# A change to a kernel

A Trainium2 kernel in raw Bass. Each change is traced through the code before it is run; then its result is given, and at the end why.

## The inputs

From the reference program:

~~~python
D_MODEL = 1024
BATCH = 1
SEQ = 1024
DEPTH = 2
GRID_W = 64
CTX_LEN = 256
HEAD_DIM = 64
GROUP_HEADS = 4
GROUP_WIDTH = GROUP_HEADS * HEAD_DIM
N_MIXERS = 4
MIX_WIDTH = N_MIXERS * GROUP_WIDTH
KV_HEADS = 2
KV_GROUPS = GROUP_HEADS // KV_HEADS
KV_WIDTH = KV_HEADS * HEAD_DIM
GDN_CONV = 3
GDN_CHUNK = 64
HGRN_CHUNK = 16
Q_BLOCK = 128
WINDOW = 128
ROPE_THETA = 10000.0
D_FF = 2816
FFN_CONV = 3
N_MOD = 6
EPS = 1e-6
NEG = -1e30
F32 = jnp.float32
IN_SIZES = (
    3 * GROUP_WIDTH,
    GROUP_WIDTH,
    2 * GROUP_HEADS,
    2 * GROUP_HEADS,
    GROUP_WIDTH,
    2 * KV_WIDTH,
    GROUP_WIDTH,
    2 * KV_WIDTH,
    GROUP_WIDTH,
    2 * GROUP_WIDTH,
    GROUP_WIDTH,
    GROUP_WIDTH,
)
IN_WIDTH = sum(IN_SIZES)
kernel_name = 'hybrid_parallel_heads_dit_block'
_drawn_inputs = setup_inputs
def setup_inputs(seed: int = 0) -> dict:
    key = jax.random.key(seed)
    ks = jax.random.split(key, 25)
    def normal(k, shape, scale):
        return jax.random.normal(k, shape, F32) * scale
    def gain(k, shape):
        return 1.0 + 0.05 * jax.random.normal(k, shape, F32)
    dt = jnp.exp(jax.random.uniform(ks[14], (DEPTH, 2, GROUP_HEADS), F32, math.log(1e-3), math.log(1e-1)))
    return {
        'x': normal(ks[0], (BATCH, SEQ, D_MODEL), 1.0),
        'c': normal(ks[1], (BATCH, D_MODEL), 1.0),
        'ctx': normal(ks[2], (BATCH, CTX_LEN, D_MODEL), 1.0),
        'c_ctx': normal(ks[3], (D_MODEL,), 1.0),
        'ada_w': normal(ks[4], (DEPTH, D_MODEL, N_MOD * D_MODEL), D_MODEL ** -0.5),
        'ada_b': normal(ks[5], (DEPTH, N_MOD * D_MODEL), 0.02),
        'norm_pre_mix': gain(ks[6], (DEPTH, D_MODEL)),
        'norm_post_mix': gain(ks[7], (DEPTH, D_MODEL)),
        'norm_pre_ffn': gain(ks[8], (DEPTH, D_MODEL)),
        'norm_post_ffn': gain(ks[9], (DEPTH, D_MODEL)),
        'w_in': normal(ks[10], (DEPTH, D_MODEL, IN_WIDTH), D_MODEL ** -0.5),
        'w_out': normal(ks[11], (DEPTH, MIX_WIDTH, D_MODEL), MIX_WIDTH ** -0.5),
        'gdn_conv_w': normal(ks[12], (DEPTH, GDN_CONV, 3 * GROUP_WIDTH), GDN_CONV ** -0.5),
        'gdn_a_log': jnp.log(jax.random.uniform(ks[13], (DEPTH, 2, GROUP_HEADS), F32, 1.0, 16.0)),
        'gdn_dt_bias': dt + jnp.log(-jnp.expm1(-dt)),
        'gdn_norm': gain(ks[15], (DEPTH, HEAD_DIM)),
        'attn_q_norm': gain(ks[16], (DEPTH, HEAD_DIM)),
        'attn_k_norm': gain(ks[17], (DEPTH, HEAD_DIM)),
        'swa_sink': normal(ks[18], (DEPTH, GROUP_HEADS), 0.5),
        'hgrn_lb_raw': normal(ks[19], (DEPTH, 2, GROUP_WIDTH), 0.5),
        'hgrn_norm': gain(ks[20], (DEPTH, HEAD_DIM)),
        'ffn_w_up': normal(ks[21], (DEPTH, D_MODEL, 2 * D_FF), D_MODEL ** -0.5),
        'ffn_conv_w': normal(ks[22], (DEPTH, FFN_CONV, 2 * D_FF), FFN_CONV ** -0.5),
        'ffn_conv_b': normal(ks[23], (DEPTH, 2 * D_FF), 0.02),
        'ffn_w_down': normal(ks[24], (DEPTH, D_FF, D_MODEL), D_FF ** -0.5),
    }
def setup_inputs(seed=0):
    import zlib
    import numpy as np
    out = dict(_drawn_inputs(seed))
    spreads = {}
    factors = {'gdn_norm': 2.953,
     'attn_q_norm': 8.0,
     'attn_k_norm': 8.0,
     'swa_sink': 59.076,
     'hgrn_lb_raw': 7.213,
     'hgrn_norm': 2.904,
     'ffn_conv_b': 4.096}
    for name, (base, spread) in spreads.items():
        noise = np.random.default_rng([zlib.crc32(name.encode()), seed]).standard_normal(out[name].shape)
        drawn = base * np.exp(spread * noise) if base else spread * noise
        out[name] = jnp.asarray(drawn.astype(out[name].dtype))
    for name, factor in factors.items():
        out[name] = (out[name] * factor).astype(out[name].dtype)
    return out
~~~

## The kernel

This version passes the check below. Parts that the changes do not touch are left out, as marked.

~~~python
from contextlib import ExitStack
import numpy as np
import concourse.bass as bass
from concourse import mybir
ALU = mybir.AluOpType
ACT = mybir.ActivationFunctionType
F32 = mybir.dt.float32
F32R = mybir.dt.float32r
U32 = mybir.dt.uint32
BF16 = mybir.dt.bfloat16
AX_X = mybir.AxisListType.X
P = 128
D_MODEL = 1024
SEQ = 1024
# ... lines 15 to 19 left out
KD = D_MODEL // P
NT = T // P
D_FF = 2816
KF = D_FF // P
FG = 2
N_FG = KF // FG
# ... lines 26 to 38 left out
V_GCONV = V_POST_FFN + KD
# ... lines 40 to 48 left out
V_SINK = V_LB + DEPTH * 4
# ... lines 50 to 63 left out
PAIRS = 6
# ... lines 65 to 104 left out
class Chip:
# ... lines 106 to 114 left out
    def sb(self, stack, name, shape, dt=F32, side=None):
        return stack.enter_context(self.nc.sbuf_tensor(f"{name}_{self.count}", shape, dt, side=side))
    def twin(self, stack, name, shape):
        whole = self.sb(stack, name, shape)
        offset = self.nc.sbuf_base - 4 * int(np.prod(shape[1:]))
        return whole, self.nc.alloc_sbuf_tensor_at(f"{name}_rest_{self.count}", shape, F32R, offset=offset)
    def banks(self, stack, name, n):
        return stack.enter_context(self.nc.psum_tensor(f"{name}_{self.count}", [P, n * 512], F32))
    def sem(self, stack, name):
        return stack.enter_context(self.nc.semaphore(f"{name}_{self.count}"))
# ... lines 125 to 144 left out
        self.sem, self.base = sem, 0
    def at(self, n):
        return self.base + n
# ... lines 148 to 219 left out
    act.activation(out, sums, ACT.Ln, scale=1.0 / width, bias=k.eps[:, 0:1]).then_inc(own, 1)
    act.wait_ge(own, 1)
    act.sem_inc(own, -1)
    act.activation(out, out, ACT.Exp, scale=-0.5).then_inc(own, 1)
# ... lines 224 to 226 left out
    def __init__(self, k, st, n, m_shift, m_scale, sq, acc, r, ps, spill=None, ada=None):
        self.k, self.n, self.m_shift, self.m_scale = k, n, m_shift, m_scale
        self.sq, self.acc, self.r, self.ps, self.spill, self.ada = sq, acc, r, ps, spill, ada
# ... lines 230 to 277 left out
        k, n, acc, r, own = self.k, self.n, self.acc, self.r, self.own_v
# ... lines 279 to 337 left out
        for lo, w in SEGS:
# ... lines 339 to 342 left out
def split_products(pe, ps, w, rhs, n_k, n, ready=None):
    for t in range(n_k):
        if ready is not None:
            pe.wait_ge(ready[t % 2], 1)
            pe.sem_inc(ready[t % 2], -1)
        for i, (a, b) in enumerate(((0, 0), (1, 0), (0, 1))):
            for lo, width in SEGS:
                if lo < n:
                    mm = pe.matmul(ps[:, lo:lo + width], w[a][:, t, :], rhs[b][:, t, lo:lo + width],
                                   start=(t == 0 and i == 0), stop=(t == n_k - 1 and i == 2))
    return mm
# ... lines 354 to 356 left out
        raw, w_lo = k.twin(st, "w_raw", [P, 2, KD, P])
        out = k.sb(st, "rows", [P, 2, T])
        sq, acc = k.sb(st, "sq", [P, 2, T]), k.sb(st, "acc", [P, T])
        ps = [k.banks(st, f"ps{s}", 3) for s in range(2)]
        w_in, w_free, hi_dve, w_pe = (k.sems(st, s, 2) for s in ("w_in", "w_free", "hi_dve", "w_pe"))
        ps_full, ps_free = k.sems(st, "ps_full", 2), k.sems(st, "ps_free", 2)
# ... lines 363 to 508 left out
def residual_phase(k, y, x, n, m_gate, reload=None):
    with k.phase() as st:
# ... lines 511 to 513 left out
        ps = k.banks(st, "ps", 3)
# ... lines 515 to 605 left out
def rows_phase(k, jobs, trig=None):
    with k.phase() as st:
        raw = k.sb(st, "raw", [P, 2, T])
# ... lines 609 to 611 left out
        ps = [k.banks(st, f"ps{s}", 3) for s in range(2)]
# ... lines 613 to 626 left out
        def scalar_front(act, s, job):
            act.wait_ge(raw_in[s], 16)
            act.sem_inc(raw_in[s], -16)
            if job.taps is not None:
                act.activation(job.dest, raw[:, s, :], ACT.Copy,
                               scale=k.vec(V_GCONV + 6 + job.taps)).then_inc(own_a, 1)
# ... lines 633 to 652 left out
        def scalar_back(act, s, job):
            if job.width is not None:
# ... lines 655 to 658 left out
                act.activation(r[:, s, :], ps[s][:, 0:T], ACT.Sqrt, scale=1.0 / job.width,
                               bias=k.eps[:, 0:1]).then_inc(own_a, 1)
# ... lines 661 to 772 left out
def gate_phase(k, pairs, oT_tile, z_tile, gain_col, n):
    with k.phase() as st:
# ... lines 775 to 777 left out
        ps = [k.banks(st, f"ps{s}", 3) for s in range(2)]
# ... lines 779 to 888 left out
def gdn_rows_phase(k, qkv):
    with k.phase() as st:
        raw = k.sb(st, "raw", [P, 3, T])
        sq = k.sb(st, "sq", [P, 2, T])
        ps = [k.banks(st, f"ps{s}", 3) for s in range(2)]
# ... lines 894 to 971 left out
def gdn_mixer_phase(k, qkv, bg_rows, out, with_ctx):
    with k.phase() as st:
# ... lines 974 to 984 left out
        last = [bg_rows[:, 2 * P * d:2 * P * (d + 1)].rearrange("q (r a f) -> q r a f", r=2, a=2) for d in range(2)]
# ... lines 986 to 994 left out
        after = k.sb(st, "after", [P, 2, NT, H])
# ... lines 996 to 1071 left out
        with k.nc.Block() as block:
            @block.tensor
            def _(pe):
                def prologue():
# ... lines 1076 to 1079 left out
                    for n in range(batches):
# ... lines 1081 to 1091 left out
                        else:
                            src = 4 if n < 10 else 2
# ... lines 1094 to 1116 left out
                def sums(f):
# ... lines 1118 to 1377 left out
            def _(act):
# ... lines 1379 to 1441 left out
                def key_solve(i):
# ... lines 1443 to 1447 left out
                    act.activation(wtn[:, :, :, :].rearrange("q d a t -> q (d a t)"), DT[:, :], ACT.Copy,
                                   scale=-1.0).then_inc(w_copied.sem, 1)
# ... lines 1450 to 1727 left out
def hgrn_mixer_phase(k, o, with_ctx):
    with k.phase() as st:
# ... lines 1730 to 1732 left out
        raw = k.sb(st, "raw", [P, 2, T])
# ... lines 1734 to 1813 left out
        with k.nc.Block() as block:
# ... lines 1815 to 1828 left out
            def _(act):
# ... lines 1830 to 1846 left out
                def gather(a, l):
                    for g in both:
                        first = 10 * g
# ... lines 1850 to 1860 left out
                def widest(a):
                    for g, (c0, w) in enumerate(groups):
                        wait_products(act, a, PAIRS - 1, g)
                        wait_read(act, "lv", a, PAIRS - 2, g)
                        src = place_of("lv", a, PAIRS - 1, g)[:, :].rearrange("q (p y) -> q p y", p=2)[:, :, 0:w * HD]\
                            .rearrange("q p (c m) -> q p c m", m=HD)
                        for r in both:
                            for x in both:
                                keys = slice(HD * r + 32 * x, HD * r + 32 * x + 32)
                                cols = slice(32 * (1 - x), 32 * (1 - x) + 32)
# ... lines 1871 to 1896 left out
            def _(dve):
# ... lines 1898 to 1922 left out
                def scale_queries(a, l, g):
                    first, last = 10 * g, min(10 * g + 10, 2 * blocks)
# ... lines 1925 to 1963 left out
                def output(a):
                    for g, (c0, w) in enumerate(groups):
                        dve.wait_ge(out_done.sem, out_done.at(2 * a + g + 1))
                        place = o[:, a, c0 * P:(c0 + w) * P].rearrange("q (c r m) -> q r c m", r=2, m=HD)
                        src = place_of("out", a, g)[:, :].rearrange("q (r y) -> q r y", r=2)[:, :, 0:w * HD]\
# ... lines 1969 to 2010 left out
            def _(pool):
                def scale(a, l, g):
                    first, last = 10 * g, 10 * g + 10
# ... lines 2014 to 2160 left out
def attention_rows_phase(k, tiles, normed, table, QA, QB, KA, KB, VO):
    with k.phase() as st:
        rot = k.sb(st, "rot", [P, 2, SEQ])
        ps = [k.banks(st, f"ps{s}", 3) for s in range(2)]
        ps_rot = k.banks(st, "ps_rot", 2)
        raw = [k.oT[:, i, :] for i in (0, 1, 4, 5)]
# ... lines 2167 to 2180 left out
        with k.nc.Block() as block:
# ... lines 2182 to 2229 left out
            def _(dve):
# ... lines 2231 to 2244 left out
                for g in range(2):
                    dve.tensor_tensor(KA[far_rows[g], g, :], raw[0][own_rows[g], :],
                                      KA[own_rows[g], g, :].bitcast(F32), ALU.subtract).then_inc(lo_dve.sem, 1)
                rope(2)
                for x in range(2):
                    dve.wait_ge(hi_done.sem, hi_done.at(3 + 2 * x))
                    dve.tensor_tensor(QB[own_rows[0], x, :], raw[1 + x][own_rows[0], :],
                                      QA[own_rows[0], x, :].bitcast(F32), ALU.subtract).then_inc(lo_dve.sem, 1)
                dve.wait_ge(lo_dve.sem, lo_dve.at(4))
            @block.gpsimd
            def _(pool):
# ... lines 2256 to 2267 left out
                for j in range(3):
                    pool.wait_ge(rot_done.sem, rot_done.at(j + 1))
                    pool.tensor_tensor(raw[j][:, 0:SEQ], raw[j][:, 0:SEQ], cos, ALU.mult).then_inc(cos_done.sem, 1)
                pool.wait_ge(cos_done.sem, cos_done.at(3))
                for x in range(2):
                    pool.wait_ge(hi_done.sem, hi_done.at(4 + 2 * x))
                    pool.tensor_tensor(QB[own_rows[1], 2 + x, :], raw[1 + x][own_rows[1], :],
                                       QA[own_rows[1], 2 + x, :].bitcast(F32), ALU.subtract).then_inc(lo_pool.sem, 1)
                pool.wait_ge(lo_pool.sem, lo_pool.at(2))
            @block.tensor
            def _(pe):
                def sums(j):
# ... lines 2280 to 2320 left out
        self.g, self.heads, self.first, self.width = g, heads, first, width
# ... lines 2322 to 2354 left out
def attention_phase(k, QA, QB, KA, KB, VO, oT_tile, window, table, with_ctx):
    with k.phase() as st:
# ... lines 2357 to 2372 left out
        scale = HD ** -0.5
# ... lines 2374 to 2391 left out
        with k.nc.Block() as block:
            @block.tensor
            def _(pe):
# ... lines 2395 to 2420 left out
                def products(n, i):
# ... lines 2422 to 2426 left out
                    for key, h, q, w, at, out, bands in blocks[n].units[i]:
                        cols = slice(key * P, (key + 1) * P)
# ... lines 2429 to 2467 left out
            def _(act):
# ... lines 2469 to 2476 left out
                def rows(n):
# ... lines 2478 to 2483 left out
                    if window:
                        if n >= 3:
                            act.wait_ge(den_done.sem, den_done.at(n - 2))
                        for e, h in enumerate(b.heads):
                            at = slice(e * b.width, (e + 1) * b.width)
                            ins = act.activation(sinks[HD:P, n % 3, at], mrow[o:o + HD, at], ACT.Exp,
                                                 scale=scale, bias=k.vecs[o:o + HD, V_SINK + h:V_SINK + h + 1])
# ... lines 2491 to 2508 left out
            def _(dve):
# ... lines 2510 to 2526 left out
                def rows(n):
# ... lines 2528 to 2533 left out
                    dve.tensor_tensor(place, mrow[o + 32:o + HD, 0:512].rearrange("p (a f) -> p a f", f=b.width),
                                      place.bitcast(F32), ALU.subtract).then_inc(mlo_done.sem, 1)
                def output(n):
                    b = blocks[n]
                    dve.wait_ge(pv_done.sem, pv_done.at(first_unit[n + 1]))
                    if window:
                        dve.wait_ge(sink_done.sem, sink_done.at(n + 1))
                        dve.tensor_tensor(share[:, n % 2, :], outs[n % 2][HD:P, 0:512], sinks[HD:P, n % 3, :],
                                          ALU.add).then_inc(den_done.sem, 1)
# ... lines 2543 to 2598 left out
class Refresh:
    def __init__(self, k, segs, orders, m_gate, m_shift, m_scale, y, sq1, sq2, acc1, acc2, r1, r2, sums):
        self.k, self.segs, self.orders = k, segs, orders
        self.m_gate, self.m_shift, self.m_scale = m_gate, m_shift, m_scale
        self.y, self.sq1, self.sq2, self.acc1, self.acc2, self.r1, self.r2, self.sums = (
            y, sq1, sq2, acc1, acc2, r1, r2, sums)
# ... lines 2605 to 2610 left out
    def mod(self, m, s, t):
        c = 1 if self.segs[s][0] >= SEQ else 0
        return self.k.mods[:, m * KD + t, c:c + 1]
    def cols(self, s):
        lo, w = self.segs[s]
        return slice(lo, lo + w)
    def square1(self, act, s, p, src):
# ... lines 2618 to 2627 left out
        act.activation(into, src, ACT.Square).then_inc(sq1_done.sem, 1)
    def add1(self, dve, s, p):
# ... lines 2630 to 2632 left out
        if p:
# ... lines 2634 to 2636 left out
            dve.tensor_tensor(acc, acc, self.sq1[:, p % 2, 0:w], ALU.add).then_inc(acc1_done.sem, 1)
# ... lines 2638 to 2653 left out
    def exp1(self, act, s):
# ... lines 2655 to 2657 left out
        act.activation(self.r1[:, 0:w], self.r1[:, 0:w], ACT.Exp, scale=-0.5).then_inc(r1_done.sem, 1)
# ... lines 2659 to 2665 left out
    def add_x(self, dve, s, p):
# ... lines 2667 to 2670 left out
        dve.tensor_tensor(x, x, self.y(s, t), ALU.add).then_inc(x_added.sem, 1)
    def square2(self, act, s, p):
        w, t = self.segs[s][1], self.orders[s][p]
# ... lines 2674 to 2683 left out
        act.activation(into, self.k.xT[:, t, self.cols(s)], ACT.Square).then_inc(sq2_done.sem, 1)
    def add2(self, dve, s, p):
        w = self.segs[s][1]
        sq2_done, acc2_done = self.mark("sq2_done"), self.mark("acc2_done")
        dve.wait_ge(sq2_done.sem, sq2_done.at(8 * s + p + 1))
        if p:
            if p > 1:
                dve.wait_ge(acc2_done.sem, acc2_done.at(7 * s + p - 1))
            dve.tensor_tensor(self.acc2[:, 0:w], self.acc2[:, 0:w], self.sq2[:, p % 2, 0:w], ALU.add)\
                .then_inc(acc2_done.sem, 1)
    def sum2(self, pe, s):
        w = self.segs[s][1]
        acc2_done, sum2_done, ln2_done = self.mark("acc2_done"), self.mark("sum2_done"), self.mark("ln2_done")
        pe.wait_ge(acc2_done.sem, acc2_done.at(7 * s + 7))
        if s:
# ... lines 2699 to 2717 stand in the diff
        if s >= 2:
            self.ln2(act, s - 2)
        if s >= 1:
            self.exp1(act, s - 1)
# ... lines 2722 to 2732 stand in the diff
        act.wait_ge(h_done.sem, h_done.at(8 * s + t + 1))
        act.activation(self.k.hi[:, t, self.cols(s)], self.k.h[:, t, self.cols(s)], ACT.Identity,
                       bias=self.mod(self.m_shift, s, t)).then_inc(hi_done.sem, 1)
    def lower(self, dve, s, t):
        hi_done, lo_done = self.mark("hi_done"), self.mark("lo_done")
        dve.wait_ge(hi_done.sem, hi_done.at(8 * s + t + 1))
        dve.scalar_tensor_tensor(self.k.lo[:, t, self.cols(s)], self.k.h[:, t, self.cols(s)],
                                 self.mod(self.m_shift, s, t), self.k.hi[:, t, self.cols(s)].bitcast(F32),
                                 ALU.add, ALU.subtract).then_inc(lo_done.sem, 1)
    def close(self):
        n = len(self.segs)
        for name in self.names:
            per = {"acc1_done": 7, "acc2_done": 7, "sum1_done": 1, "ln1_done": 1, "r1_done": 1, "sum2_done": 1,
                   "ln2_done": 1, "r2_done": 1}.get(name, 8)
            self.k.mark(name).base += per * n
def segment_products(pe, place, w, rhs, cols, n_k, wait=None):
    for t in range(n_k):
        if wait is not None:
            wait(t)
        for i, (a, b) in enumerate(((0, 0), (1, 0), (0, 1))):
            mm = pe.matmul(place, w[a][:, t, :], rhs[b][:, t, cols],
                           start=(t == 0 and i == 0), stop=(t == n_k - 1 and i == 2))
    return mm
def mix_out_ffn_phase(k, a, layer, n):
    with k.phase() as st:
        f = k.xT
        segs = [(0, 512)] + [(lo, 256) for lo in range(512, n, 256)]
        last = len(segs) - 1
        tiles = range(KD)
        orders = [list(tiles) if s % 2 == 0 else list(reversed(tiles)) for s in range(last + 1)]
        wu_hi = k.sb(st, "wu_hi", [P, 2, KD, P], F32R)
        wu_raw, wu_lo = k.twin(st, "wu_raw", [P, 2, KD, P])
        wd_hi = k.sb(st, "wd_hi", [P, FG, D_MODEL], F32R)
        wd_raw, wd_lo = k.twin(st, "wd_raw", [P, FG, D_MODEL])
        g_hi, at_g = k.sb(st, "g_hi", [P, 2, FG, T], F32R), k.nc.sbuf_base
        at_g -= 4 * 2 * FG * T
        g_whole, g_lo = k.twin(st, "g_whole", [P, 2, FG, T])
# ... lines 2770 to 2776 stand in the diff
        w_more, more_raw = over("w_more", [P, KD, P], at_g + 24576, F32R), over("more_raw", [P, KD, P], at_g + 28672)
        more_lo = over("more_lo", [P, KD, P], at_g + 28672, F32R)
        sq1, sq2 = over("sq1", [P, 2, 512], at_g + 32768), over("sq2", [P, 2, 512], at_g + 36864)
        acc1, acc2 = over("acc1", [P, 2, 512], at_y), over("acc2", [P, 512], at_y + 4096)
        r1, r2 = over("r1", [P, 512], at_y + 6144), over("r2", [P, 512], at_y + 8192)
        by_tile = "p (t m) -> p t m"
        w_raw, w_hi, w_lo = ([u[:, 1]] + [d[:, q, :].rearrange(by_tile, m=P) for q in range(2)] + [m[:, :, :]]
                             for u, d, m in ((wu_raw, wd_raw, more_raw), (wu_hi, wd_hi, w_more), (wu_lo, wd_lo, more_lo)))
        if last % 2:
            w_raw, w_hi, w_lo = w_raw[::-1], w_hi[::-1], w_lo[::-1]
        instances = [(s, p, orders[s][p]) for s in range(last + 1) for p in tiles]
# ... lines 2788 to 2799 left out
        ref = Refresh(k, segs, orders, 2, 3, 4, lambda s, t: mixed[s % 2][:, t, 0:segs[s][1]],
                      sq1, sq2, acc1, acc2, r1, r2, sums)
        sq1_done, x_added, lo_done = k.mark("sq1_done"), k.mark("x_added"), k.mark("lo_done")
        wu_in, wu_free, wu_pool, wu_pe = (k.sems(st, s, 2) for s in ("wu_in", "wu_free", "wu_pool", "wu_pe"))
        wd_in, wd_free, wd_pool, wd_pe = (k.sems(st, s, 2) for s in ("wd_in", "wd_free", "wd_pool", "wd_pe"))
        up_act, down_dve, ps_free, centre_dve, y_free = (
            k.sems(st, s, 2) for s in ("up_act", "down_dve", "ps_free", "centre_dve", "y_free"))
# ... lines 2807 to 2813 stand in the diff
            return ps[i % 2][:, at:at + w]
        def cols(s):
            lo, w = segs[s]
            return slice(lo, lo + w)
        def nth_in(j):
            return len([m for m in range(j + 1) if loads[m][0] % 4 == loads[j][0] % 4])
        def load_up(sp, j, u, s):
            sp.wait_ge(wu_free[s], 1)
            sp.sem_inc(wu_free[s], -1)
            sp.dma_start(wu_raw[:, s], a["w_up"][layer, s * KF + j * FG + u]).then_inc(wu_in[s], 16)
        def load_down(sp, j):
            for u in range(FG):
# ... lines 2826 to 2831 stand in the diff
            for s in range(2):
                load_up(sp, j, 1, s)
            if not last:
                for s in range(2):
                    load_up(sp, j + 1, 0, s)
        def tensor_first_up(pe):
            pe.wait_ge(evicted.sem, evicted.at(end))
            for g, (lo, w) in enumerate(segs):
                if g == last - 1:
                    ref.sum2(pe, last)
                for s in range(2):
                    if g == 0:
                        pe.wait_ge(wu_pe[s], 1)
                        pe.sem_inc(wu_pe[s], -1)
                        pe.wait_ge(ps_free[s], 1)
                        pe.sem_inc(ps_free[s], -1)
                    mm = segment_products(pe, ps[s][:, lo:lo + w], (wu_hi[:, s], wu_lo[:, s]), (k.hi, k.lo), cols(g), KD,
                                          lambda t: pe.wait_ge(lo_done.sem, lo_done.at(8 * g + t + 1)))
                    if g == len(segs) - 1:
# ... lines 2851 to 2853 left out
        def tensor_tile(pe, s):
            pe.wait_ge(wu_pe[s], 1)
            pe.sem_inc(wu_pe[s], -1)
            pe.wait_ge(ps_free[s], 1)
            pe.sem_inc(ps_free[s], -1)
            split_products(pe, ps[s], (wu_hi[:, s], wu_lo[:, s]), (k.hi, k.lo), KD, n).then_inc(up_act[s], 1)
        def tensor_up(pe):
# ... lines 2861 to 2867 stand in the diff
            pe.wait_ge(g_pe, FG)
# ... lines 2869 to 2878 stand in the diff
            act.activation(wu_hi[:, s], wu_raw[:, s], ACT.Copy).then_inc(own["act"], 1)
# ... lines 2880 to 2890 stand in the diff
        def centre(act, j, u, s):
            act.wait_ge(up_act[s], 1)
            act.sem_inc(up_act[s], -1)
            act.sem_inc(wu_free[s], 1)
            act.wait_ge(y_free[s], 1)
            act.sem_inc(y_free[s], -1)
            act.activation(k.taps[:, s, 0:4], k.vecs[:, bass.ds(V_FCONV + s * KF + j * FG + u, 4, 2 * KF)],
                           ACT.Copy).then_inc(own["act"], 1)
            act.wait_ge(own["act"], 1)
            act.sem_inc(own["act"], -1)
            act.activation(y[:, s, 0:n], ps[s][:, 0:n], ACT.Identity, scale=k.taps[:, s, 1:2],
                           bias=k.taps[:, s, 3:4]).then_inc(own["act"], 1)
# ... lines 2903 to 2905 left out
        def scalar_group(act, j, parity, first=False, last=False):
            for u in range(FG):
# ... lines 2908 to 2920 left out
                if u == 0 and not first:
                    round_down(act)
                act.wait_ge(whole_act, 1)
                act.sem_inc(whole_act, -1)
                act.activation(g_hi[:, parity, u, 0:n], g_whole[:, parity, u, 0:n], ACT.Copy).then_inc(own["act"], 1)
# ... lines 2926 to 2928 left out
        def vector_up(dve):
            for u in range(FG):
                for s in range(2):
                    dve.wait_ge(centre_dve[s], 1)
                    dve.sem_inc(centre_dve[s], -1)
                    for lo, hi in parts:
                        dve.scalar_tensor_tensor(y[:, s, lo + 1:hi], ps[s][:, lo:hi - 1],
                                                 k.taps[:, s, 0:1], y[:, s, lo + 1:hi],
                                                 ALU.mult, ALU.add).then_inc(own["dve"], 1)
                        dve.wait_ge(own["dve"], 1)
                        dve.sem_inc(own["dve"], -1)
                        dve.scalar_tensor_tensor(y[:, s, lo:hi - 1], ps[s][:, lo + 1:hi],
                                                 k.taps[:, s, 2:3], y[:, s, lo:hi - 1],
                                                 ALU.mult, ALU.add).then_inc(own["dve"], 1)
                        dve.wait_ge(own["dve"], 1)
# ... lines 2944 to 2963 stand in the diff
            pool.sem_inc(wu_pool[s], -1)
            pool.tensor_tensor(wu_lo[:, s], wu_raw[:, s], wu_hi[:, s].bitcast(F32), ALU.subtract)\
                .then_inc(own["pool"], 1)
# ... lines 2967 to 2977 stand in the diff
                pool.sem_inc(wd_pe[u], 1)
        def pool_group(pool, parity, first=False, last=False):
            for u in range(FG):
# ... lines 2981 to 2987 left out
                pool.tensor_tensor(g_whole[:, parity, u, 0:n], y[:, 0, 0:n], y[:, 1, 0:n], ALU.mult)\
# ... lines 2989 to 2994 left out
                if u == 0 and not first:
                    rest_down(pool)
                pool.wait_ge(hi_pool, 1)
                pool.sem_inc(hi_pool, -1)
                pool.tensor_tensor(g_lo[:, parity, u, 0:n], g_whole[:, parity, u, 0:n],
                                   g_hi[:, parity, u, 0:n].bitcast(F32), ALU.subtract).then_inc(own["pool"], 1)
# ... lines 3001 to 3003 left out
        with k.nc.Block() as block:
            @block.sync
            def _(sp):
                def spill(s):
                    sp.wait_ge(x_added.sem, x_added.at(8 * s + 8))
                    sp.dma_start(k.x_dram[:, :, cols(s)], k.xT[:, :, cols(s)]).then_inc(spilled.sem, 16)
                for j, (t, before) in enumerate(loads):
# ... lines 3011 to 3014 left out
                    sp.dma_start(w_raw[t % 4], a["w_out"][layer, t]).then_inc(w_in[t % 4].sem, 16)
                    if j == 5:
                        sp.dma_start(wu_raw[:, 0], a["w_up"][layer, 0]).then_inc(wu_in[0], 16)
                sp.wait_ge(out_done.sem, out_done.at(end - 3))
                sp.dma_start(wu_raw[:, 1], a["w_up"][layer, KF]).then_inc(wu_in[1], 16)
# ... lines 3020 to 3022 left out
                sync_group(sp, 0, first=True)
                with sp.Fori(0, N_FG // 2 - 1) as i:
                    for b in range(2):
# ... lines 3026 to 3032 stand in the diff
                    pe.wait_ge(w_lo_done.sem, w_lo_done.at(load_of[i] + 1))
                    if i >= 4:
                        pe.wait_ge(sq1_done.sem, sq1_done.at(i - 3))
                    def halves(u):
                        pe.wait_ge(o_lo_done.sem, o_lo_done.at(8 * s + u + 1))
                    segment_products(pe, place_of(i), (w_hi[t % 4], w_lo[t % 4]), (k.hi, k.o_lo), cols(s), KD,
                                     halves if p == 0 else None).then_inc(out_done.sem, 1)
                    if s >= 2 and p == 0:
                        ref.sum2(pe, s - 2)
                    if s and p == 0:
                        ref.sum1(pe, s - 1)
                ref.sum2(pe, last - 1)
                ref.sum1(pe, last)
                tensor_first_up(pe)
                with pe.Fori(0, N_FG // 2) as i:
# ... lines 3048 to 3054 stand in the diff
                    act.activation(k.hi[:, t, cols(s)], k.oT[:, t, cols(s)], ACT.Copy).then_inc(o_hi_done.sem, 1)
                def evict(i):
                    s, p, t = instances[i]
# ... lines 3058 to 3060 left out
                    act.activation(mixed[s % 2][:, t, 0:segs[s][1]], place_of(i), ACT.Copy).then_inc(evicted.sem, 1)
                    ref.square1(act, s, p, place_of(i))
                for t in tiles:
# ... lines 3064 to 3073 stand in the diff
                                ref.upper(act, s - 2, u)
                    if s < last:
                        round_o(s + 1, p)
# ... lines 3077 to 3085 stand in the diff
                with act.Fori(0, N_FG // 2 - 1) as i:
                    for b in range(2):
# ... lines 3088 to 3097 stand in the diff
                    dve.wait_ge(o_hi_done.sem, o_hi_done.at(8 * s + t + 1))
                    dve.tensor_tensor(k.o_lo[:, t, cols(s)], k.oT[:, t, cols(s)], k.hi[:, t, cols(s)].bitcast(F32),
                                      ALU.subtract).then_inc(o_lo_done.sem, 1)
                def rest_w(j):
                    q = loads[j][0] % 4
                    dve.wait_ge(w_hi_done.sem, w_hi_done.at(j + 1))
                    dve.tensor_tensor(w_lo[q], w_raw[q], w_hi[q].bitcast(F32), ALU.subtract).then_inc(w_lo_done.sem, 1)
                for s in range(2):
                    dve.sem_inc(ps_free[s], 1)
                    dve.sem_inc(wd_free[s], 1)
                for t in tiles:
                    rest_o(0, t)
                    if t in (1, 3, 5):
                        rest_w(t // 2)
                for i, (s, p, t) in enumerate(instances):
# ... lines 3113 to 3123 stand in the diff
                            for u in group:
                                ref.add_x(dve, s - 1, u)
# ... lines 3126 to 3136 stand in the diff
                dve.wait_ge(evicted.sem, evicted.at(end))
                dve.wait_ge(out_done.sem, out_done.at(end))
# ... lines 3139 to 3156 stand in the diff
                vector_down(dve, first=True)
                vector_up(dve)
                vector_down(dve)
                with dve.Fori(0, N_FG // 2 - 1) as i:
# ... lines 3161 to 3167 stand in the diff
                    dve.wait_ge(wd_free[s], 1)
                    dve.sem_inc(wd_free[s], -1)
            @block.gpsimd
            def _(pool):
                for s in range(2):
                    pool.sem_inc(y_free[s], 1)
                def weights(j):
# ... lines 3175 to 3177 left out
                def first_up(s):
                    pool.wait_ge(wu_in[s], 16)
                    pool.sem_inc(wu_in[s], -16)
                    pool.tensor_copy(wu_hi[:, s], wu_raw[:, s]).then_inc(own["pool"], 1)
                    pool.wait_ge(own["pool"], 1)
                    pool.sem_inc(own["pool"], -1)
                    pool.tensor_tensor(wu_lo[:, s], wu_raw[:, s], wu_hi[:, s].bitcast(F32), ALU.subtract)\
# ... lines 3185 to 3188 left out
                for j in range(len(loads)):
                    weights(j)
                    if j == 7:
                        first_up(0)
                first_up(1)
                pool_group(pool, 0, first=True)
                with pool.Fori(0, N_FG // 2 - 1) as i:
                    for b in range(2):
# ... lines 3197 to 3203 stand in the diff
        ref.close()
        for q in range(4):
            w_in[q].base += 16 * len([t for t, _ in loads if t % 4 == q])
        for m, count in ((w_hi_done, len(loads)), (w_lo_done, len(loads)), (o_hi_done, end), (o_lo_done, end),
                         (out_done, end), (evicted, end), (spilled, 16 * (last + 1))):
            m.base += count
def store_phase(k, a):
    with k.phase() as st:
        done = k.sem(st, "done")
        with k.nc.Block() as block:
            @block.sync
            def _(sp):
                sp.dma_start(a["out"], k.xT[:, :, 0:SEQ]).then_inc(done, 16)
                sp.wait_ge(done, 16)
                sp.sem_inc(done, -16)
def build(nc, a):
    k = Chip(nc)
    with ExitStack() as st:
        k.whole = st
# ... lines 3223 to 3228 left out
        k.eps = k.sb(st, "eps", [P, 1])
# ... lines 3230 to 3236 left out
        for layer in range(DEPTH):
# ... lines 3238 to 3261 left out
def layouts(x, c, ctx, c_ctx, ada_w, ada_b, norm_pre_mix, norm_post_mix, norm_pre_ffn, norm_post_ffn,
            w_in, w_out, gdn_conv_w, gdn_a_log, gdn_dt_bias, gdn_norm, attn_q_norm, attn_k_norm,
            swa_sink, hgrn_lb_raw, hgrn_norm, ffn_w_up, ffn_conv_w, ffn_conv_b, ffn_w_down):
    def cols(v):
        return np.asarray(v).reshape(-1, P).T
    def tiles(w, n_k):
# ... lines 3268 to 3279 left out
    w_in, vecs, ins = np.asarray(w_in), [], []
# ... lines 3281 to 3283 left out
        for at in (0, 512):
            q = rest[:, at:at + 256].reshape(-1, H, HD)[:, heads]
            rest[:, at:at + 256] = q.reshape(-1, 256)
        last = np.zeros((D_MODEL, P), w.dtype)
# ... lines 3288 to 3323 left out
~~~

## The check

Each version is built for the chip and then run in the instruction-level simulator with its race detector on. The run must end, and the outputs must be finite and agree with the reference within bounds. A version can fail by a data race, a semaphore race, a deadlock, NaN or inf, wrong values, a read of memory that it has not written, or a refusal by the build. The simulator fills memory that was never written with NaN and refuses most reads of bytes that still belong to an earlier tile.

## Change 1, to the kernel above

~~~diff
--- before.py
+++ after.py
@@ -2699,19 +2699,22 @@
             pe.wait_ge(ln2_done.sem, ln2_done.at(s))
         pe.matmul(self.sums[1][:, 0:w], self.k.const(C_ONES), self.acc2[:, 0:w], start=True, stop=True)\
             .then_inc(sum2_done.sem, 1)
+    def factor2_of(self, s):
+        w = self.segs[s][1]
+        at = 256 * (s % 2)
+        return self.r2[:, at:at + w]
     def ln2(self, act, s):
         w = self.segs[s][1]
         sum2_done, ln2_done, h_done = (self.mark(m) for m in "sum2_done ln2_done h_done".split())
         act.wait_ge(sum2_done.sem, sum2_done.at(s + 1))
         if s:
-            act.wait_ge(h_done.sem, h_done.at(8 * s))
-        act.activation(self.r2[:, 0:w], self.sums[1][:, 0:w], ACT.Ln, scale=1.0 / D_MODEL, bias=self.k.eps[:, 0:1])\
+            act.wait_ge(h_done.sem, h_done.at(8 * max(s - 1, 1)))
+        act.activation(self.factor2_of(s), self.sums[1][:, 0:w], ACT.Ln, scale=1.0 / D_MODEL, bias=self.k.eps[:, 0:1])\
             .then_inc(ln2_done.sem, 1)
     def exp2(self, act, s):
-        w = self.segs[s][1]
         ln2_done, r2_done = self.mark("ln2_done"), self.mark("r2_done")
         act.wait_ge(ln2_done.sem, ln2_done.at(s + 1))
-        act.activation(self.r2[:, 0:w], self.r2[:, 0:w], ACT.Exp, scale=-0.5).then_inc(r2_done.sem, 1)
+        act.activation(self.factor2_of(s), self.factor2_of(s), ACT.Exp, scale=-0.5).then_inc(r2_done.sem, 1)
     def factors(self, act, s):
         if s >= 1:
             self.ln1(act, s - 1)
@@ -2722,11 +2725,10 @@
         if s >= 2:
             self.exp2(act, s - 2)
     def scale_x(self, dve, s, t):
-        w = self.segs[s][1]
         r2_done, h_done = self.mark("r2_done"), self.mark("h_done")
         dve.wait_ge(r2_done.sem, r2_done.at(s + 1))
         dve.scalar_tensor_tensor(self.k.h[:, t, self.cols(s)], self.k.xT[:, t, self.cols(s)],
-                                 self.mod(self.m_scale, s, t), self.r2[:, 0:w], ALU.mult, ALU.mult)\
+                                 self.mod(self.m_scale, s, t), self.factor2_of(s), ALU.mult, ALU.mult)\
             .then_inc(h_done.sem, 1)
     def upper(self, act, s, t):
         h_done, hi_done = self.mark("h_done"), self.mark("hi_done")
@@ -2770,7 +2772,8 @@
         y = k.sb(st, "y", [P, 2, T])
         at_y = k.nc.sbuf_base - 4 * 2 * T
         ps = [k.banks(st, f"ps{s}", 3) for s in range(2)]
-        sums = [k.banks(st, f"sum{s}", 1) for s in range(2)]
+        spare = k.banks(st, "spare", 2)
+        sums = [spare[:, 0:512], spare[:, 512:1024]]
         def over(name, shape, offset, dt=F32):
             return k.nc.alloc_sbuf_tensor_at(f"{name}_{k.count}", shape, dt, offset=offset)
         mixed = [over("mixed_even", [P, KD, 512], at_g), over("mixed_odd", [P, KD, 256], at_g + 16384)]
@@ -2807,7 +2810,10 @@
         taps_act, gate_pool, value_pool, whole_act, hi_pool, g_pe = (
             k.sem(st, s) for s in ("taps_act", "gate_pool", "value_pool", "whole_act", "hi_pool", "g_pe"))
         own = {e: k.sem(st, f"own_{e}") for e in ("act", "dve", "pool")}
+        spare_dve, spare_free = k.sem(st, "spare_dve"), k.sem(st, "spare_free")
         parts = conv_parts(n)
+        whole = "p s t m -> p s (t m)"
+        last_raw, last_hi, last_lo = (x[:, :, :, :].rearrange(whole) for x in (wu_raw, wu_hi, wu_lo))
         def place_of(i):
             w = segs[instances[i][0]][1]
             at = 512 * (i % 4 // 2)
@@ -2826,6 +2832,11 @@
                 sp.wait_ge(wd_free[u], 1)
                 sp.sem_inc(wd_free[u], -1)
                 sp.dma_start(wd_raw[:, u], a["w_down"][layer, j * FG + u]).then_inc(wd_in[u], 16)
+        def load_last_down(sp):
+            for u in range(FG):
+                sp.wait_ge(wu_free[u], 1)
+                sp.sem_inc(wu_free[u], -1)
+                sp.dma_start(last_raw[:, u], a["w_down"][layer, (N_FG - 1) * FG + u]).then_inc(wd_in[u], 16)
         def sync_group(sp, j, first=False, last=False):
             if not first:
                 load_down(sp, j - 1)
@@ -2861,7 +2872,7 @@
             for u in range(FG):
                 for s in range(2):
                     tensor_tile(pe, s)
-        def tensor_down(pe, parity):
+        def tensor_down(pe, parity, w=(wd_hi, wd_lo)):
             for u in range(FG):
                 pe.wait_ge(wd_pe[u], 1)
                 pe.sem_inc(wd_pe[u], -1)
@@ -2869,10 +2880,21 @@
             pe.sem_inc(g_pe, -FG)
             for o in range(KD):
                 s, cols = o % 2, slice(o * P, (o + 1) * P)
-                pe.wait_ge(ps_free[s], 1)
-                pe.sem_inc(ps_free[s], -1)
-                split_products(pe, ps[s], (wd_hi[:, :, cols], wd_lo[:, :, cols]), (g_hi[:, parity], g_lo[:, parity]),
-                               FG, n).then_inc(down_dve[s], 1)
+                weights, g = [x[:, :, cols] for x in w], (g_hi[:, parity], g_lo[:, parity])
+                if o == 1:
+                    pe.wait_ge(spare_free, 1)
+                    pe.sem_inc(spare_free, -1)
+                    for at in range(0, SEQ, 512):
+                        mm = segment_products(pe, spare[:, at:at + 512], weights, g, slice(at, at + 512), FG)
+                    if n > SEQ:
+                        pe.wait_ge(ps_free[1], 1)
+                        pe.sem_inc(ps_free[1], -1)
+                        mm = segment_products(pe, ps[1][:, SEQ:n], weights, g, slice(SEQ, n), FG)
+                    mm.then_inc(spare_dve, 1)
+                else:
+                    pe.wait_ge(ps_free[s], 1)
+                    pe.sem_inc(ps_free[s], -1)
+                    split_products(pe, ps[s], weights, g, FG, n).then_inc(down_dve[s], 1)
         def round_up(act, s):
             act.wait_ge(wu_in[s], 16)
             act.sem_inc(wu_in[s], -16)
@@ -2880,11 +2902,11 @@
             act.wait_ge(own["act"], 1)
             act.sem_inc(own["act"], -1)
             act.sem_inc(wu_pool[s], 1)
-        def round_down(act):
+        def round_down(act, hi=wd_hi, raw=wd_raw):
             for u in range(FG):
                 act.wait_ge(wd_in[u], 16)
                 act.sem_inc(wd_in[u], -16)
-                act.activation(wd_hi[:, u], wd_raw[:, u], ACT.Copy).then_inc(own["act"], 1)
+                act.activation(hi[:, u], raw[:, u], ACT.Copy).then_inc(own["act"], 1)
                 act.wait_ge(own["act"], 1)
                 act.sem_inc(own["act"], -1)
                 act.sem_inc(wd_pool[u], 1)
@@ -2944,20 +2966,32 @@
                         dve.sem_inc(own["dve"], -1)
                     dve.sem_inc(ps_free[s], 1)
                     dve.sem_inc(value_pool if s else taps_act, 1)
-        def vector_down(dve, first=False):
+        def vector_down(dve, first=False, last_group=False):
+            def add(o, src, lo, hi):
+                if first:
+                    ins = dve.tensor_copy(f[:, o, lo:hi], src)
+                else:
+                    ins = dve.tensor_tensor(f[:, o, lo:hi], src, f[:, o, lo:hi], ALU.add)
+                ins.then_inc(own["dve"], 1)
+                dve.wait_ge(own["dve"], 1)
+                dve.sem_inc(own["dve"], -1)
             for o in range(KD):
                 s = o % 2
+                if o == 1:
+                    dve.wait_ge(spare_dve, 1)
+                    dve.sem_inc(spare_dve, -1)
+                    add(o, spare[:, :], 0, SEQ)
+                    dve.sem_inc(spare_free, 1)
+                    if n > SEQ:
+                        add(o, ps[1][:, SEQ:n], SEQ, n)
+                        dve.sem_inc(ps_free[1], 1)
+                    continue
                 dve.wait_ge(down_dve[s], 1)
                 dve.sem_inc(down_dve[s], -1)
-                if o == KD - 1:
+                if o == KD - 1 and not last_group:
                     for u in range(FG):
                         dve.sem_inc(wd_free[u], 1)
-                if first:
-                    dve.tensor_copy(f[:, o, 0:n], ps[s][:, 0:n]).then_inc(own["dve"], 1)
-                else:
-                    dve.tensor_tensor(f[:, o, 0:n], ps[s][:, 0:n], f[:, o, 0:n], ALU.add).then_inc(own["dve"], 1)
-                dve.wait_ge(own["dve"], 1)
-                dve.sem_inc(own["dve"], -1)
+                add(o, ps[s][:, 0:n], 0, n)
                 dve.sem_inc(ps_free[s], 1)
         def rest_up(pool, s):
             pool.wait_ge(wu_pool[s], 1)
@@ -2967,11 +3001,11 @@
             pool.wait_ge(own["pool"], 1)
             pool.sem_inc(own["pool"], -1)
             pool.sem_inc(wu_pe[s], 1)
-        def rest_down(pool):
+        def rest_down(pool, hi=wd_hi, raw=wd_raw, lo=wd_lo):
             for u in range(FG):
                 pool.wait_ge(wd_pool[u], 1)
                 pool.sem_inc(wd_pool[u], -1)
-                pool.tensor_tensor(wd_lo[:, u], wd_raw[:, u], wd_hi[:, u].bitcast(F32), ALU.subtract)\
+                pool.tensor_tensor(lo[:, u], raw[:, u], hi[:, u].bitcast(F32), ALU.subtract)\
                     .then_inc(own["pool"], 1)
                 pool.wait_ge(own["pool"], 1)
                 pool.sem_inc(own["pool"], -1)
@@ -3026,7 +3060,7 @@
                         sync_group(sp, i * 2 + (1 + b))
                 sync_group(sp, N_FG - 2)
                 sync_group(sp, N_FG - 1, last=True)
-                load_down(sp, N_FG - 1)
+                load_last_down(sp)
             @block.tensor
             def _(pe):
                 for i, (s, p, t) in enumerate(instances):
@@ -3048,7 +3082,7 @@
                     for b in range(2):
                         tensor_up(pe)
                         tensor_down(pe, b)
-                tensor_down(pe, 0)
+                tensor_down(pe, 0, (last_hi, last_lo))
             @block.scalar
             def _(act):
                 def round_o(s, t):
@@ -3064,10 +3098,10 @@
                     round_o(0, t)
                 for i, (s, p, t) in enumerate(instances):
                     evict(i)
-                    if p == 0:
+                    if p == 1:
                         ref.factors(act, s)
-                    if 1 <= p <= 4:
-                        for u in (2 * p - 2, 2 * p - 1):
+                    if 2 <= p <= 5:
+                        for u in (2 * p - 4, 2 * p - 3):
                             if s >= 1:
                                 ref.square2(act, s - 1, u)
                             if s >= 2:
@@ -3077,9 +3111,11 @@
                 ref.factors(act, last + 1)
                 for u in tiles:
                     ref.square2(act, last, u)
-                    ref.upper(act, last - 1, u)
+                ref.upper(act, last - 1, 0)
                 ref.ln2(act, last)
                 ref.exp2(act, last)
+                for u in tiles[1:]:
+                    ref.upper(act, last - 1, u)
                 for u in tiles:
                     ref.upper(act, last, u)
                 scalar_group(act, 0, 0, first=True)
@@ -3088,10 +3124,7 @@
                         scalar_group(act, i * 2 + (1 + b), 1 - b)
                 scalar_group(act, N_FG - 2, 1)
                 scalar_group(act, N_FG - 1, 0, last=True)
-                round_down(act)
-                for s in range(2):
-                    act.wait_ge(wu_free[s], 1)
-                    act.sem_inc(wu_free[s], -1)
+                round_down(act, last_hi, last_raw)
             @block.vector
             def _(dve):
                 def rest_o(s, t):
@@ -3113,11 +3146,11 @@
                     ref.add1(dve, s, p)
                     if i + 3 in fresh:
                         rest_w(fresh[i + 3])
-                    if s and p == 1:
+                    if s and p == 2:
                         dve.wait_ge(evicted.sem, evicted.at(8 * s))
                         dve.wait_ge(out_done.sem, out_done.at(8 * s))
-                    if 1 <= p <= 4:
-                        group = (2 * p - 2, 2 * p - 1)
+                    if 2 <= p <= 5:
+                        group = (2 * p - 4, 2 * p - 3)
                         if s >= 1:
                             for u in group:
                                 ref.scale_y(dve, s - 1, u)
@@ -3126,11 +3159,11 @@
                         if s >= 2:
                             for u in group:
                                 ref.scale_x(dve, s - 2, u)
-                    if s >= 1 and 1 <= p <= 5:
-                        for u in range(max(2 * p - 3, 0), min(2 * p - 1, KD)):
+                    if s >= 1 and 2 <= p <= 6:
+                        for u in range(max(2 * p - 5, 0), min(2 * p - 3, KD)):
                             ref.add2(dve, s - 1, u)
-                    if s >= 2 and 1 <= p <= 5:
-                        for u in range(max(2 * p - 3, 0), min(2 * p - 1, KD)):
+                    if s >= 2 and 2 <= p <= 6:
+                        for u in range(max(2 * p - 5, 0), min(2 * p - 3, KD)):
                             ref.lower(dve, s - 2, u)
                     if s < last:
                         rest_o(s + 1, p)
@@ -3139,18 +3172,23 @@
                 for u in range(KD + 2):
                     if u < KD:
                         ref.scale_y(dve, last, u)
-                        ref.scale_x(dve, last - 1, u)
                     if 1 <= u <= KD:
                         ref.add_x(dve, last, u - 1)
-                        ref.lower(dve, last - 1, u - 1)
                     if u >= 2:
                         ref.add2(dve, last, u - 2)
+                for u in tiles:
+                    ref.scale_x(dve, last - 1, u)
+                    if u > 1:
+                        ref.lower(dve, last - 1, u - 2)
+                for u in range(KD - 2, KD):
+                    ref.lower(dve, last - 1, u)
                 for u in tiles:
                     ref.scale_x(dve, last, u)
                     if u > 1:
                         ref.lower(dve, last, u - 2)
                 for u in range(KD - 2, KD):
                     ref.lower(dve, last, u)
+                dve.sem_inc(spare_free, 1)
                 vector_up(dve)
                 vector_up(dve)
                 dve.wait_ge(spilled.sem, spilled.at(16 * (last + 1)))
@@ -3161,7 +3199,9 @@
                     for b in range(2):
                         vector_up(dve)
                         vector_down(dve)
-                vector_down(dve)
+                vector_down(dve, last_group=True)
+                dve.wait_ge(spare_free, 1)
+                dve.sem_inc(spare_free, -1)
                 for s in range(2):
                     dve.wait_ge(ps_free[s], 1)
                     dve.sem_inc(ps_free[s], -1)
@@ -3197,7 +3237,7 @@
                         pool_group(pool, 1 - b)
                 pool_group(pool, 1)
                 pool_group(pool, 0, last=True)
-                rest_down(pool)
+                rest_down(pool, last_hi, last_raw, last_lo)
                 for s in range(2):
                     pool.wait_ge(y_free[s], 1)
                     pool.sem_inc(y_free[s], -1)
~~~

### Trace

1. The hunks, in order.
   - `factor2_of(s)` gives r2 columns `256*(s%2)` onward; `ln2`, `exp2` and `scale_x` use it, and the `ln2` wait becomes `8 * max(s - 1, 1)`.
   - The two one-bank `sums` become halves of a two-bank `spare`.
   - New semaphores `spare_dve` and `spare_free`; views `last_raw`, `last_hi`, `last_lo` over the wu buffers.
   - `load_last_down` gates on `wu_free` and fills the wu slots, signalling `wd_in`.
   - `tensor_down` and `vector_down` send o = 1 to `spare` plus `ps[1][:, SEQ:n]`.
   - `round_down` and `rest_down` take buffers as arguments.
   - The ACT final drain of `wu_free` goes; the last `wd_free` increment goes; DVE drains `spare_free`.
   - Refresh work moves one p later, and its tail is reordered on ACT and DVE.

2. Space for r2 and PSUM. With n = 1280 the segments are widths 512, 256, 256, 256, so last = 3. The r2 tile is [P, 512] at `at_y + 8192`, ending at 10240, the end of y (4*2*1280). Slices: s=0 takes 0:512, s=1 takes 256:512, s=2 takes 0:256, s=3 takes 256:512, all inside. PSUM holds 3 + 3 + 2 = 8 banks, as before.

3. Can a new factor overwrite one still being read? `ln2(1)` waits h_done 8, so `scale_x(0)` has finished with all 512 columns. `ln2(2)` also waits 8; it writes 0:256, while `scale_x(1)` may be reading 256:512. `ln2(3)` waits 16, so segment 1 is finished. Each read is covered. The single sums[1] bank is still guarded by `pe.wait_ge(ln2_done.sem, ln2_done.at(s))`.

4. The shifted loop. ACT runs `factors(s)` after evicting p=1, while PE issues `sum2(s-2)` and `sum1(s-1)` after product p=0 of s, so ACT waits only for work already issued. At p=2..5 the groups are (0,1), (2,3), (4,5), (6,7). `add2` runs 0; 1,2; 3,4; 5,6; 7 for p=2..6, eight calls, and `lower` the same. ACT `square2(3)` needs sq2 slot 1 free, which follows from `add2(1)`; DVE reaches that in p=3 needing, of the `square2` results, only `square2(1)` from p=2. No cycle forms. The wait bodies in lines 2618-2627 and 2674-2683 are left out.

5. The tail. DVE runs u=0..9 with `scale_y(u)`, `add_x(u-1)`, `add2(u-2)`; ACT runs `factors(4)` and then eight `square2`. `square2(3)` would need `add2(1)`, at u=3, whose input was added at u=2. ACT then does `upper(last-1, 0)`, met by the first `scale_x(last-1)`, and `ln2(3)`, which needs `sum2(3)`. PE issues that at `g == last - 1`, that is g=2, before any `lo_done` wait for g=2; g=0 and 1 were lowered in the loop. `lower(last-1, 1)` waits for an `upper` behind `ln2(last)`, but that chain asks nothing further from DVE. With n=1024, last=2: g=0, then `sum2(2)`; it also closes. Done and hi counts still rise in segment order.

6. First PE use of `spare` after the sums. DVE runs `dve.sem_inc(spare_free, 1)` after the waits in `scale_x(last)` on `r2_done`, which follows `ln2(last)`; the sums[0] reader `ln1(last)` is behind `r1_done`. PE waits `spare_free` in `tensor_down`. Both halves are free by then.

7. Balance of the new down path.
   - n=1280: o=0 takes `ps_free[0]`; o=1 takes `spare_free` and `ps_free[1]`; DVE waits `spare_dve`, adds 0:1024, waits own, returns `spare_free`, adds 1024:1280, waits own, returns `ps_free[1]`.
   - n=1024: neither side touches `ps_free[1]` at o=1; `down_dve[1]` then has three uses on both sides.
   - `mm.then_inc(spare_dve, 1)` is on the last matmul. The Trainium skill's TensorE page says matmuls start and complete in program order, so one increment covers all three places.
   - Each place is one bank (512, 512, 256 fp32), with start on its first matmul only. VectorE reads one PSUM input and the SBUF tile f, which is legal. The final `spare_free` wait finds the 1 DVE just returned.

8. `wd_free`. N_FG = 11. Before: 1 initial + 11 releases against 11 loads + 1 final wait. After: 1 + 10 against 10 loads (j = 0..9) + 1 wait. Balanced.

9. `wu_free`. Each slot has 22 tiles, so 22 releases from `centre`; 21 feed `load_up`, and the 22nd now feeds `load_last_down` in place of the removed ACT wait. Does that release cover every user? The twin places lo on the raw bytes. Pool's read of raw precedes `wu_pe`, PE's reads of hi and lo precede `up_act`, and ACT increments `wu_free` only after waiting on it. A slot is KD*P = 1024 floats, equal to D_MODEL, so the view and the DMA shapes agree, and the tiles are 20 and 21.

10. `wd_in` now serves two targets. Load 9 is consumed by `round_down(act)` at u=0 of group 10. The 22nd releases come from `centre` for u=1, after that on ACT as the printed loop suggests (lines 2908-2920 are left out), so the increments of 16 do not mix. `wd_pool`: ACT's last `round_down` follows the u=1 `whole_act` wait, which Pool raises after `rest_down` of group 9. Ordered too.

11. `wd_pe` is the delicate one. PE runs up(10), down(9), down(10). The last load no longer waits for down(9), so Pool may raise `wd_pe[u]` for group 10 before PE subtracts group 9's. Could PE be fooled? The value may reach 2. PE's first wait is met by the first increment, already made by Pool in program order. After the subtraction of 1, the second wait needs the second increment. Both come from Pool, so neither can stand for the other. `g_pe` has the same shape: Pool group 10 depends on vector_up(10), not on down(9), so its count can likewise run ahead. The data also hold: group 9 reads wd buffers and group 10 reads wu buffers.

12. Operands. `last_hi` and `last_lo` are float32r like wd_hi and wd_lo; ACT writes hi, Pool writes lo and touches only SBUF. `last_raw` is written by DMA before ACT reads it. Two more semaphores are small against the 256 on the core, of which some are reserved.

13. Weighing. No certain fault appears. The riskiest new access is the early last down load and its `wd_pe` increment, which a strict semaphore check might dislike; buffer reuse is closed by `sp.wait_ge(wu_free[u], 1)` and the order by `pe.sem_inc(wd_pe[u], -1)` between PE's two waits. The left-out square and scale waits carry some remaining risk. The forecast is a pass.

Verdict before the run: it passes the check (chance of passing: 80 in 100).

### Result

The version passed the check. It also gave the right result on a Trainium2 chip.

## Why change 1 passed

A near version deadlocked:

~~~text
DeadlockException: Deadlock detected!
simulate(): machine quiescent with 64 timeline(s) still parked — deadlock:
  core 0 I-12697: parked on SemWait { wait: SyncWait { sync_type: semaphore, id: 250, ant_name: Some("wu_free0_19"), wait_mode: sem_ge_imm, wait_value: Some(1), wait_reg: None }, receive_overhead_ns: 0 }
  core 0 I-13887: parked on SemWait { wait: SyncWait { sync_type: semaphore, id: 174, ant_name: Some("mark25_5"), wait_mode: sem_ge_imm, wait_value: Some(66), wait_reg: None }, receive_overhead_ns: 29 }
~~~

From that version to this one:

~~~diff
--- before.py
+++ after.py
@@ -2700,4 +2700,8 @@
         pe.matmul(self.sums[1][:, 0:w], self.k.const(C_ONES), self.acc2[:, 0:w], start=True, stop=True)\
             .then_inc(sum2_done.sem, 1)
+    def factor2_of(self, s):
+        w = self.segs[s][1]
+        at = 256 * (s % 2)
+        return self.r2[:, at:at + w]
     def ln2(self, act, s):
         w = self.segs[s][1]
@@ -2705,12 +2709,11 @@
         act.wait_ge(sum2_done.sem, sum2_done.at(s + 1))
         if s:
-            act.wait_ge(h_done.sem, h_done.at(8 * s))
-        act.activation(self.r2[:, 0:w], self.sums[1][:, 0:w], ACT.Ln, scale=1.0 / D_MODEL, bias=self.k.eps[:, 0:1])\
+            act.wait_ge(h_done.sem, h_done.at(8 * max(s - 1, 1)))
+        act.activation(self.factor2_of(s), self.sums[1][:, 0:w], ACT.Ln, scale=1.0 / D_MODEL, bias=self.k.eps[:, 0:1])\
             .then_inc(ln2_done.sem, 1)
     def exp2(self, act, s):
-        w = self.segs[s][1]
         ln2_done, r2_done = self.mark("ln2_done"), self.mark("r2_done")
         act.wait_ge(ln2_done.sem, ln2_done.at(s + 1))
-        act.activation(self.r2[:, 0:w], self.r2[:, 0:w], ACT.Exp, scale=-0.5).then_inc(r2_done.sem, 1)
+        act.activation(self.factor2_of(s), self.factor2_of(s), ACT.Exp, scale=-0.5).then_inc(r2_done.sem, 1)
     def factors(self, act, s):
         if s >= 1:
@@ -2723,9 +2726,8 @@
             self.exp2(act, s - 2)
     def scale_x(self, dve, s, t):
-        w = self.segs[s][1]
         r2_done, h_done = self.mark("r2_done"), self.mark("h_done")
         dve.wait_ge(r2_done.sem, r2_done.at(s + 1))
         dve.scalar_tensor_tensor(self.k.h[:, t, self.cols(s)], self.k.xT[:, t, self.cols(s)],
-                                 self.mod(self.m_scale, s, t), self.r2[:, 0:w], ALU.mult, ALU.mult)\
+                                 self.mod(self.m_scale, s, t), self.factor2_of(s), ALU.mult, ALU.mult)\
             .then_inc(h_done.sem, 1)
     def upper(self, act, s, t):
~~~

The riskiest place is the reordered tail. ACT now issues `ref.upper(act, last - 1, 0)`, then `ref.ln2(act, last)`, and only then the other seven `upper`. DVE interleaves `scale_x(last - 1, u)` with `lower(last - 1, u - 2)`.

For n=1280, last is 3. In the near version r2 was one buffer and `ln2(3)` waited `h_done.at(8 * s)`, 24 relative to the base. At u=3 DVE has issued `scale_x` 0 to 3, at most 20, and then `lower(2, 1)` waits for hi_done 18. The second `upper` stands behind `ln2(3)` on ACT, so this is a cycle.

The message prints `mark25_5` with wait value 66 and does not name the pair. Since 66 is 8*8+2, it fits a second-tile lo_done wait over a base that is a multiple of 8, so PE is likely waiting for `lower(last - 1, 1)`. The parked `wu_free0_19` wait is likely downstream.

`factor2_of` puts segments 2 and 3 in different halves of r2. `ln2(3)` therefore needs only `8 * max(s - 1, 1)` = 16, and the loop supplies that before the tail. The old kernel kept one r2 safely because every `upper(last - 1, u)` preceded `ln2(last)`. The rule, that queues waiting on each other's later instructions park for ever, follows from the code's waits; the message shows the stop.

The trace in hindsight. Steps 3 and 5 together decide it. Step 3 recounts the `ln2` waits as 8, 8 and 16 over disjoint or finished columns; step 5 finds `lower(last-1, 1)` waiting behind `ln2(last)` and needing nothing more from DVE. Step 5 leaves its closing line unquoted: the relative wait of 16, met in the loop. Step 13 ranks the early last down load as riskiest, while the near run broke on the `ln2` order.

Step 4 rests on the left-out square bodies, and step 10 on left-out lines of the scalar group. The pass settles for the checker the doubt in steps 11 and 13 about `wd_pe` reaching 2; the correct chip run shows a right result there.

To carry over. When an instruction is moved ahead of others on one queue, check that its wait can be met by what the other queue issues before it needs those delayed instructions. Where a shared buffer forces the longer wait, check that the split buffer's slices and the relaxed count agree for every segment.
